# A change to a kernel

A Trainium2 kernel in raw Bass. Each change is traced through the code before it is run; then its result is given, and at the end why.

## The inputs

From the reference program:

~~~python
D_MODEL = 1024
BATCH = 1
SEQ = 256
DEPTH = 1
CHUNK = 64
LEFT_CHUNKS = 8
BAND = LEFT_CHUNKS + 1
ATTN_HEADS = 8
HEAD_DIM = 64
ATTN_WIDTH = ATTN_HEADS * HEAD_DIM
REL_MAX = 256
REL_SIZE = (CHUNK - 1) + REL_MAX + 1
SSM_WIDTH = D_MODEL // 2
SSM_GROUP = 16
SSM_GROUPS = SSM_WIDTH // SSM_GROUP
SSM_STATE = 64
DT_MIN = 0.001
DT_MAX = 0.1
N_BRANCHES = 2
IN_WIDTH = 3 * ATTN_WIDTH + SSM_WIDTH + N_BRANCHES * D_MODEL
N_EXPERTS = 32
TOP_K = 4
D_EXPERT = D_MODEL
SWIGLU_LIMIT = 7.0
SWIGLU_ALPHA = 1.702
EXPERT_BLOCK = 256
LN_EPS = 1e-5
DEEPNORM_ALPHA = (2 * DEPTH) ** 0.25
DEEPNORM_BETA = (8 * DEPTH) ** -0.25
NEG_INF = -1e30
kernel_name = "streaming_hybrid_relattn_s5_moe"
~~~

The reference program's inputs, by name, type and shape:

~~~text
x: float32 [1, 256, 1024]
ln_in_g: float32 [1024]
ln_in_b: float32 [1024]
w_in: float32 [1, 1024, 4096]
b_gate: float32 [1, 2048]
rel_bias: float32 [1, 8, 320]
lam_re: float32 [1, 32, 64]
lam_im: float32 [1, 32, 64]
log_dt: float32 [1, 32]
ssm_b_re: float32 [1, 32, 64, 16]
ssm_b_im: float32 [1, 32, 64, 16]
ssm_c_re: float32 [1, 32, 16, 64]
ssm_c_im: float32 [1, 32, 16, 64]
ssm_d: float32 [1, 512]
w_glu: float32 [1, 512, 1024]
w_up_attn: float32 [1, 512, 1024]
w_up_ssm: float32 [1, 512, 1024]
w_o: float32 [1, 1024, 1024]
ln1_g: float32 [1, 1024]
ln1_b: float32 [1, 1024]
router_w: float32 [1, 1024, 32]
router_b: float32 [1, 32]
w_gate_up: float32 [1, 32, 1024, 2048]
b_gate_up: float32 [1, 32, 2048]
w_down: float32 [1, 32, 1024, 1024]
b_down: float32 [1, 32, 1024]
ln2_g: float32 [1, 1024]
ln2_b: float32 [1, 1024]
~~~

## The kernel

This version passes the check below. Parts that the changes do not touch are left out, as marked.

~~~python
from contextlib import ExitStack
import numpy as np
import concourse.bass as bass
from concourse import mybir
F32 = mybir.dt.float32
I32 = mybir.dt.int32
U32 = mybir.dt.uint32
ALU = mybir.AluOpType
ACT = mybir.ActivationFunctionType
AX_X = mybir.AxisListType.X
P = 128
T = 256
TT = T // P
D = 1024
KD = D // P
# ... lines 16 to 23 left out
E = 32
TOPK = 4
CAP = 64
ROUNDS = T // CAP
# ... lines 28 to 31 left out
ALPHA = 2.0 ** 0.25
# ... lines 33 to 36 left out
FAR = 1000.0
# ... lines 38 to 40 left out
O_ID, O_UP, O_SLOT, O_TIME, O_MASK, O_ALPHA, O_END = 0, 128, 256, 384, 640, 642, 770
def trunk_and_moe(nc, x, w_in, w_glu, w_ua, w_us, w_o, w_gu, w_dn, rel_bias, router_w, router_b,
                  cols_d, bc_d, consts_d, lnrows_d, bgu_d, bdn_d, out):
    with ExitStack() as ctx:
        def sb(name, shape, dt=F32):
            return ctx.enter_context(nc.sbuf_tensor(name, shape, dt))
        def sem(name):
            return ctx.enter_context(nc.semaphore(name))
# ... lines 49 to 82 left out
        Gd = wide[:, 0:TT * P].rearrange("p (a e) -> p a e", a=TT)
# ... lines 84 to 92 left out
        rows = mid[:, 0:2048].rearrange("p (r d) -> p r d", r=2)
        actT = mid[:, 0:512].rearrange("p (k c) -> p k c", k=4)
        ysb = mid[:, 512:1024]
        Pm = mid[:, 1024:1280].rearrange("p (a s) -> p a s", a=TT)
# ... lines 97 to 99 left out
        ln2_rows = [hT_mem[:, 1024:2048], mid[:, 2048:3072]]
        attnT_m = sb("attnT", [P, 1024])
        attnT = attnT_m[:, :].rearrange("p (j t) -> p j t", j=KA)
        GTz = attnT_m[:, :].rearrange("p (a f t) -> p a f t", a=2, f=2)
        consts = sb("consts", [P, O_END])
        ident = consts[:, O_ID:O_ID + 128]
        upper = consts[:, O_UP:O_UP + 128]
        slots = consts[:, O_SLOT:O_SLOT + 128]
# ... lines 108 to 111 left out
        posx = sb("posx", [P, TT, ROUNDS * E + 2])
        gx = sb("gx", [P, TT, ROUNDS * E])
        decay = sb("decay", [P, ST])
        turn = sb("turn", [P, ST])
        stat = sb("stat", [P, TT, 2, 6])
        mv = sb("mv", [P, TT, 2])
        rstd = sb("rstd", [P, TT])
# ... lines 119 to 121 left out
        logits = sb("logits", [P, TT, E])
# ... lines 123 to 126 left out
        mask = sb("mask", [P, TT, E])
        rwb = sb("rwb", [P, E])
        cmax = sb("cmax", [P, 1])
        cint = sb("cint", [P, 1], I32)
        rw = posx[:, :, :].rearrange("p a e -> p (a e)")[:, 0:KD * E].rearrange("p (k e) -> p k e", k=KD)
        oneh = attnT_m[:, 256:512].rearrange("p (a k e) -> p a k e", a=TT, k=TOPK)
        oneg = attnT_m[:, 512:768].rearrange("p (a k e) -> p a k e", a=TT, k=TOPK)
        GdT = attnT_m[:, 768:1024]
        ones = sb("ones", [P, P])
        ps = [ctx.enter_context(nc.psum_tensor(f"ps{i}", [P, 512], F32)) for i in range(8)]
        psA, psB, psY, psM = ps[4], ps[5], ps[6], ps[7]
        x_in = [sem(f"x_in{i}") for i in range(TT)]
        const_in, cols_in, bc_in, relb_in, rb_in = (sem(n) for n in ("const_in", "cols_in", "bc_in", "relb_in", "rb_in"))
        rw_in, lnin_in, ln1_in, bgu_in, bdn_in, ln2_in = (sem(n) for n in ("rw_in", "lnin_in", "ln1_in", "bgu_in", "bdn_in", "ln2_in"))
        w_loaded = [sem(f"w_loaded{s}") for s in range(4)]
        gu_loaded = [[sem(f"gu_loaded{a}_{k}") for k in range(KD)] for a in range(2)]
        dn_loaded = [sem(f"dn_loaded{j}") for j in range(4)]
        vec_chain, act_chain, pool_chain = sem("vec_chain"), sem("act_chain"), sem("pool_chain")
        xhat_ready, hT_psum, hT_act, hT_vec = sem("xhat_ready"), sem("hT_psum"), sem("hT_act"), sem("hT_vec")
        dt_ready, lam_ready, decay_ready, turn_ready, sin_ready, coef_ready = (
            sem(n) for n in ("dt_ready", "lam_ready", "decay_ready", "turn_ready", "sin_ready", "coef_ready"))
        ang_ready, table_ready = sem("ang_ready"), sem("table_ready")
        bt_ready, ct_ready, h_ready = sem("bt_ready"), sem("ct_ready"), sem("h_ready")
        proj_done, proj_act, proj_vec = sem("proj_done"), sem("proj_act"), sem("proj_vec")
        bu_psum, bu_used, s_ready, y_psum, y_used = (sem(n) for n in ("bu_psum", "bu_used", "s_ready", "y_psum", "y_used"))
        glu_psum, glu_sig, glu_ready = sem("glu_psum"), sem("glu_sig"), sem("glu_ready")
        gelu_arg, gelu_sig, gelu_ready = sem("gelu_arg"), sem("gelu_sig"), sem("gelu_ready")
        score_psum, score_used, max_ready, exp_done, p_norm = (sem(n) for n in ("score_psum", "score_used", "max_ready", "exp_done", "p_norm"))
        pt_psum, pt_act, pt_vec, pv_psum, attn_ready = (sem(n) for n in ("pt_psum", "pt_act", "pt_vec", "pv_psum", "attn_ready"))
        mix_ready, wo_done, h1_ready, h1T_psum, h1T_act, h1T_vec = (sem(n) for n in ("mix_ready", "wo_done", "h1_ready", "h1T_psum", "h1T_act", "h1T_vec"))
        ln1_done = sem("ln1_done")
        logit_psum, top_ready, topexp, mask_ready, pos_psum, gd_ready, gdT_psum, gdT_ready = (
            sem(n) for n in ("logit_psum", "top_ready", "topexp", "mask_ready", "pos_psum", "gd_ready", "gdT_psum", "gdT_ready"))
        gd_zero, bdn_zero = sem("gd_zero"), sem("bdn_zero")
        gdT_used, var_ready, rstd_ready = sem("gdT_used"), sem("var_ready"), sem("rstd_ready")
        slots_ready, count_ready, pad_ready = sem("slots_ready"), sem("count_ready"), sem("pad_ready")
        gtz_zero = sem("gtz_zero")
        p_ready, gather_psum, xt_ready = sem("p_ready"), sem("gather_psum"), sem("xt_ready")
        sel_ready, gu_done, gu_used, dn_used = sem("sel_ready"), sem("gu_done"), sem("gu_used"), sem("dn_used")
        pg_ready, gt_psum, gt_ready = sem("pg_ready"), sem("gt_psum"), sem("gt_ready")
        xg_ready, ab_free, lin_ready, sig_ready, act_ready = (sem(n) for n in ("xg_ready", "ab_free", "lin_ready", "sig_ready", "act_ready"))
        at_psum, at_ready, y_ready = sem("at_psum"), sem("at_ready"), sem("y_ready")
        combined, out_ready, out_done = sem("combined"), sem("out_ready"), sem("out_done")
# ... lines 170 to 175 stand in the diff
        blocks += [w.rearrange("(k p) n -> p k n", p=P) for w in (w_glu, w_us, w_ua)]
        blocks += [w_o[:, c:c + 512].rearrange("(k p) n -> p k n", p=P) for c in (0, 512)]
        def bank_of(g):
            return ps[g % 2][:, 0:T]
        def read_by_act(g):
            return g < G_US
# ... lines 182 to 190 left out
        def _(sp):
            def load_block(i):
                if i >= 4:
                    sp.wait_ge(*used_up[i - 4])
# ... lines 195 to 197 left out
                for a in range(2):
                    ks = slice(a * nk // 2, (a + 1) * nk // 2)
                    sp.dma_start(dst[:, ks, :], src[:, ks, :]).then_inc(w_loaded[i % 4], 16)
            for tt in range(TT):
                sp.dma_start(h[:, tt, :], x[tt * P:(tt + 1) * P, :]).then_inc(x_in[tt], 16)
            load_block(0)
            sp.dma_start(bc_raw, bc_d).then_inc(bc_in, 16)
            for i in range(1, 4):
                load_block(i)
            for a in range(2):
                sp.dma_start(relb[CHUNK * a:CHUNK * a + CHUNK, :, :],
# ... lines 209 to 211 left out
            def load_gu(e, a, k):
                sp.dma_start(gu_ring[:, a, k, :], gu_src(e, k)).then_inc(gu_loaded[a][k], 16)
            def load_dn(e, j):
                sp.dma_start(dn_ring[:, 2 * j:2 * j + 2, :], dn_src(e, j)).then_inc(dn_loaded[j], 16)
            sp.wait_ge(pv_psum, 2)
            sp.wait_ge(glu_psum, 4)
# ... lines 218 to 221 left out
            sp.wait_ge(h_ready, 1)
            for r in range(2):
                sp.dma_start(rows[:, r, :], lnrows_d[2 + r:3 + r, :].to_broadcast([P, D])).then_inc(ln1_in, 16)
            load_gu(1, 1, 0)
            load_gu(1, 1, 1)
            sp.wait_ge(proj_done, G_UA)
            load_gu(0, 0, 2)
            load_gu(0, 0, 3)
            sp.wait_ge(proj_done, G_END)
            load_gu(0, 0, 4)
            load_gu(0, 0, 5)
            sp.wait_ge(mix_ready, KD)
            load_gu(1, 1, 6)
            load_gu(1, 1, 7)
            sp.wait_ge(wo_done, 3)
            load_gu(0, 0, 6)
            load_gu(0, 0, 7)
            sp.wait_ge(wo_done, 4)
            load_gu(0, 0, 1)
            load_gu(0, 0, 0)
            def gu_loads(n, e, a):
                for i, k in enumerate(K_ORDER):
                    if i % 2 == 0:
                        sp.wait_ge(gu_used, n * KD + (i + 2 - 2 * KD))
                    sp.dma_start(gu_ring[:, a, k, :],
                                 w_gu[bass.ds(e, 1), k * P:(k + 1) * P, :].rearrange("o p n -> (o p) n")).then_inc(gu_loaded[a][k], 16)
            def dn_loads(n, e):
                for i, j in enumerate(J_ORDER):
                    if i % 2 == 0:
                        sp.wait_ge(dn_used, n * 4 + (i + 2 - 4))
                    sp.dma_start(dn_ring[:, 2 * j:2 * j + 2, :],
                                 w_dn[bass.ds(e, 1), 2 * j * P:2 * (j + 1) * P, :].rearrange("o (k p) n -> p (o k) n", p=P)).then_inc(dn_loaded[j], 16)
            swap = PAIRS - 3
            with sp.Fori(1, swap) as it:
# ... lines 256 to 264 left out
            with sp.Fori(swap + 1, PAIRS) as it:
# ... lines 266 to 268 left out
            sp.wait_ge(count_ready, 1)
            fullest = sp.value_load(cint[0:1, 0:1], min_val=0, max_val=T)
            with sp.If(fullest > CAP):
                with sp.Fori(1, ROUNDS) as rnd:
                    with sp.Fori(0, PAIRS) as pair:
                        for a in range(2):
                            n, e = rnd * E + pair * 2 + a, pair * 2 + a
                            gu_loads(n, e, a)
                            dn_loads(n, e)
# ... lines 278 to 286 stand in the diff
            def link(ins):
                chain[0] += 1
                ins.then_inc(act_chain, 1)
                act.wait_ge(act_chain, chain[0])
            act.dma_start(cols[:, :], cols_d).then_inc(cols_in, 16)
            act.dma_start(consts[:, :], consts_d).then_inc(const_in, 16)
            act.dma_start(rwb[:, :], router_b.to_broadcast([P, E])).then_inc(rb_in, 16)
# ... lines 294 to 298 left out
            def tables(b):
# ... lines 300 to 303 left out
                act.activation(cosT[:, b], cosT[:, b], ACT.Copy, scale=-2.0, bias=1.0).then_inc(table_ready, 1)
# ... lines 305 to 312 left out
            def evac(g):
                act.wait_ge(proj_done, g + 1)
                src = bank_of(g)
                if g < G_Q:
                    ins = act.activation(uT[:, g - G_U, :], src, ACT.Copy)
                elif g < G_K:
                    ins = act.activation(QT[:, g - G_Q, :], src, ACT.Copy, scale=HD ** -0.5)
                elif g < G_V:
                    ins = act.activation(KT[:, g - G_K, :], src, ACT.Copy)
                elif g < G_GATE:
                    a, c = divmod(g - G_V, 2)
                    ins = act.activation(V[:, a, c * 256:(c + 1) * 256], src, ACT.Copy)
# ... lines 325 to 355 left out
            for i in (1, 3, 5):
                act.wait_ge(pt_psum, i + 1)
                dst = (PT0[:, 2 * i:2 * i + 2, :] if i < 4 else PT1[:, 4 * (i - 4):4 * (i - 4) + 4, :])
                act.activation(dst.rearrange("p h t -> p (h t)"), ps[2 + i][:, :], ACT.Copy).then_inc(pt_act, 1)
            for tt in range(TT):
                act.wait_ge(h1T_psum, 2 * tt + 2)
                act.activation(h1T[:, 4:8, tt * P:(tt + 1) * P], ps[2 * tt + 1][:, :].rearrange("p (k t) -> p k t", k=4), ACT.Copy).then_inc(h1T_act, 1)
# ... lines 363 to 373 stand in the diff
                    act.wait_ge(xg_ready, n + 1)
                    act.activation(sig, xg, ACT.Sigmoid, scale=SWALPHA).then_inc(sig_ready, 1)
                    if a == 1:
                        act.wait_ge(gather_psum, it * 2 + 3)
                        act.activation(XT[:, 0:4, :].rearrange("p k c -> p (k c)"), psM[:, :], ACT.Copy).then_inc(xt_ready, 1)
                    act.wait_ge(gt_psum, n + 2)
                    act.activation(GTz[0:64, a, 0, :], psY[0:64, 0:256], ACT.Copy).then_inc(gt_ready, 1)
                    act.activation(GTz[64:128, a, 1, :], psY[64:128, 0:256], ACT.Copy).then_inc(gt_ready, 1)
                    act.wait_ge(at_psum, n + 1)
                    act.activation(actT[:, :, :].rearrange("p k c -> p (k c)"), psY[:, :], ACT.Copy).then_inc(at_ready, 1)
                    if a == 1:
                        act.wait_ge(gather_psum, it * 2 + 4)
                        act.activation(XT[:, 4:8, :].rearrange("p k c -> p (k c)"), psA[:, :], ACT.Copy).then_inc(xt_ready, 1)
            with act.Fori(0, PAIRS) as it:
                pair_work(it)
            act.wait_ge(count_ready, 1)
            fullest = act.value_load(cint[0:1, 0:1], min_val=0, max_val=T)
            with act.If(fullest > CAP):
                with act.Fori(1, ROUNDS) as rnd:
# ... lines 393 to 397 left out
        def _(pool):
            chain = [0]
            def link(ins):
                chain[0] += 1
                ins.then_inc(pool_chain, 1)
                pool.wait_ge(pool_chain, chain[0])
            norms = [0]
            def inverse_deviation(tt):
                norms[0] += 1
                pool.wait_ge(var_ready, norms[0])
                pool.tensor_tensor(rstd[:, tt:tt + 1], mv[:, tt, 1:2], half_power[:, :], ALU.pow).then_inc(rstd_ready, 1)
            pool.memset(ones[:, :], 1.0).then_inc(pad_ready, 1)
# ... lines 410 to 425 left out
            link(pool.tensor_tensor(ctw[:, 0], ctw[:, 0], ctw[:, 1], ALU.subtract))
            link(pool.tensor_tensor(ctw[:, 2], ctw[:, 2], ctw[:, 3], ALU.add))
            for hf in range(2):
                q, c = slice(64 * hf, 64 * hf + 64), slice(GS * hf, GS * hf + GS)
                link(pool.tensor_copy(CT[q, 0, :, c], ctw[q, 0]))
                ins = pool.tensor_scalar(CT[q, 1, :, c], ctw[q, 2], -1.0, None, ALU.mult)
                if hf == 0:
# ... lines 433 to 435 left out
            for r in range(2):
                pool.dma_start(rows[:, r, :], lnrows_d[r:r + 1, :].to_broadcast([P, D])).then_inc(lnin_in, 16)
            pool.memset(bdn[E:2 * E, :], 0.0).then_inc(bdn_zero, 1)
            pool.memset(bdn[2 * E:P, :], 0.0).then_inc(bdn_zero, 1)
            pool.dma_start(bdn[0:E, :], bdn_d).then_inc(bdn_in, 16)
            pool.wait_ge(bdn_zero, 2)
            pool.wait_ge(lnin_in, 32)
            link(pool.tensor_tensor(h[:, :, :], h[:, :, :], rows[:, 0, :].unsqueeze(1).to_broadcast([P, TT, D]), ALU.mult))
# ... lines 444 to 450 stand in the diff
            def pair_work(it, pair):
                for a in range(2):
                    n, e = it * 2 + a, pair * 2 + a
                    pool.wait_ge(gu_done, n + 1)
                    picked = ident.rearrange("p (q e) -> p q e", q=4)[:, :, bass.ds(e, 1)].to_broadcast([P, 4, CAP])
                    pool.tensor_tensor(sel4[a], picked, ones[:, 0:CAP].unsqueeze(1).to_broadcast([P, 4, CAP]), ALU.mult).then_inc(sel_ready, 1)
# ... lines 457 to 459 left out
            pool.memset(GTz[0:64, :, 1, :], 0.0).then_inc(gtz_zero, 1)
            pool.wait_ge(gtz_zero, 1)
            pool.memset(GTz[64:128, :, 0, :], 0.0).then_inc(gtz_zero, 1)
            pool.wait_ge(gtz_zero, 2)
            for r in range(2):
                pool.dma_start(ln2_rows[r], lnrows_d[4 + r:5 + r, :].to_broadcast([P, D])).then_inc(ln2_in, 16)
            with pool.Fori(1, PAIRS) as it:
                pair_work(it, it)
            pool.wait_ge(count_ready, 1)
            fullest = pool.value_load(cint[0:1, 0:1], min_val=0, max_val=T)
            with pool.If(fullest > CAP):
                with pool.Fori(1, ROUNDS) as rnd:
# ... lines 472 to 477 left out
        @block.vector
        def _(dve):
            chain = [0]
            def link(ins):
                chain[0] += 1
# ... lines 483 to 516 stand in the diff
            dve.wait_ge(dt_ready, 1)
            dve.tensor_tensor(L(1), lre, L(0), ALU.mult).then_inc(lam_ready, 1)
            link(dve.tensor_tensor(L(2), lim, L(0), ALU.mult))
            link(dve.tensor_scalar(L(3), L(2), INV_2PI, None, ALU.mult))
            link(dve.tensor_scalar(L(4), L(3), MAGIC, -MAGIC, ALU.add, ALU.add))
            dve.tensor_tensor(turn[:, :], L(3), L(4), ALU.subtract).then_inc(turn_ready, 1)
            dve.wait_ge(turn_ready, 1)
            for k in (2, 3, 6, 7):
                dve.wait_ge(hT_psum, k // 2 + 1)
                dve.tensor_scalar(hT[:, k, :], ps[4 + k // 2][:, (k % 2) * T:(k % 2) * T + T], cols[:, C_G + k:C_G + k + 1],
                                  cols[:, C_B + k:C_B + k + 1], ALU.mult, ALU.add).then_inc(hT_vec, 1)
            def phases(b):
# ... lines 529 to 533 left out
                link(dve.tensor_scalar(tmp, ang, MAGIC, -MAGIC, ALU.add, ALU.add))
                dve.tensor_tensor(ang, ang, tmp, ALU.subtract).then_inc(ang_ready, 1)
# ... lines 536 to 541 left out
            link(dve.tensor_scalar(L(7), L(7), -2.0, 1.0, ALU.mult, ALU.add))
            link(dve.tensor_tensor(L(8), decay[:, :], L(7), ALU.mult))
            link(dve.tensor_scalar(L(8), L(8), 1.0, None, ALU.subtract))
# ... lines 545 to 547 left out
            link(dve.tensor_tensor(L(10), L(10), L(11), ALU.add))
            link(dve.reciprocal(L(10), L(10)))
            for o, (a1, b1, a2, b2, op) in ((12, (8, lre, 9, lim, ALU.add)), (13, (9, lre, 8, lim, ALU.subtract))):
# ... lines 551 to 557 left out
            def ssm_block(b):
# ... lines 559 to 561 left out
                for j in range(2):
                    v = slice(2 * j, 2 * j + 2)
# ... lines 564 to 568 left out
                    chain[0] += 2
                    dve.tensor_tensor(z_re[:, v], z_re[:, v], tmp_both[:, :, 1], ALU.add).then_inc(vec_chain, 1)
                    dve.tensor_tensor(z_im[:, v], z_im[:, v], tmp_both[:, :, 0], ALU.subtract).then_inc(vec_chain, 1)
                    dve.wait_ge(vec_chain, chain[0])
                for zz in (z_re, z_im):
                    for i in range(4):
                        n = 4 * b + i
                        dve.tensor_tensor_scan(zz[:, i], decay[:, n:n + 1].to_broadcast([P, T]), zz[:, i], 0.0,
                                               ALU.mult, ALU.add).then_inc(vec_chain, 1)
                        chain[0] += 1
                dve.wait_ge(vec_chain, chain[0])
                if b >= 1:
                    dve.wait_ge(y_psum, b)
                chain[0] += 2
                dve.tensor_tensor(s_re, z_re, cs, ALU.mult).then_inc(vec_chain, 1)
                dve.tensor_tensor(tmp, z_im, sn, ALU.mult).then_inc(vec_chain, 1)
                dve.wait_ge(vec_chain, chain[0])
                link(dve.tensor_tensor(s_re, s_re, tmp, ALU.subtract))
                chain[0] += 2
                dve.tensor_tensor(s_im, z_re, sn, ALU.mult).then_inc(vec_chain, 1)
                dve.tensor_tensor(tmp, z_im, cs, ALU.mult).then_inc(vec_chain, 1)
                dve.wait_ge(vec_chain, chain[0])
                dve.tensor_tensor(s_im, s_im, tmp, ALU.add).then_inc(s_ready, 1)
                dve.wait_ge(s_ready, b + 1)
            def y_block(b):
                dve.wait_ge(y_psum, b + 1)
                dve.scalar_tensor_tensor(out=uT[:, b, :], in0=uT[:, b, :], scalar=cols[:, C_D + b:C_D + b + 1],
                                         in1=ps[6 + b // 2][:, (b % 2) * 256:(b % 2) * 256 + 256], op0=ALU.mult, op1=ALU.add).then_inc(y_used, 1)
# ... lines 597 to 608 left out
            link(dve.tensor_scalar(gel, gel, GELU_A, 1.0, ALU.mult, ALU.add))
# ... lines 610 to 613 left out
            for a, Sx in ((1, S1), (0, S0)):
                for c in range(2):
                    nk = CHUNK * (2 * a + c + 1)
                    q = slice(64 * c, 64 * c + 64)
                    rev = slice(nk - 1, None, -1)
                    for half in range(2 * (a + 1)):
                        dve.wait_ge(score_psum, half // 2 + 1 if a else 3)
                        hs = 2 if a else 4
                        hh = slice(4 * (half // 2) + half % 2, 4 * (half // 2) + half % 2 + 2 * hs - 1, 2)
                        src = ps[2 + half] if a else ps[6 + half]
                        src = src[q, :].rearrange("p (h k) -> p h k", h=hs)[:, :, 0:nk]
                        dve.tensor_tensor(Sx[q, hh, 0:nk], src, relb[q, hh, rev], ALU.add).then_inc(score_used, 1)
            dve.wait_ge(score_used, 12)
            for a, Sx in ((0, S0), (1, S1)):
                link(dve.tensor_reduce(negmax[:, a, :], Sx, AX_X, ALU.max))
# ... lines 629 to 659 left out
            for n in range(8):
                dve.wait_ge(proj_done, G_UA + n + 1)
                if n >= 2:
                    dve.wait_ge(mix_ready, n - 1)
                dve.tensor_tensor(gel[:, n % 2, :], bank_of(G_UA + n), gatesT[:, n, :], ALU.mult).then_inc(proj_vec, 1)
                dve.wait_ge(proj_vec, 8 + n + 1)
# ... lines 666 to 674 stand in the diff
            def choose(a):
                dve.wait_ge(logit_psum, a + 1)
                link(dve.tensor_tensor(logits[:, a, :], ps[4 + a][:, 0:E], rwb[:, :], ALU.add))
                link(dve.max(top[:, a, :], logits[:, a, :]))
                link(dve.max_index(topi[:, a, :], top[:, a, :], logits[:, a, :]))
                chain[0] += 1
                dve.tensor_copy(topf[:, a, 0:7], topi[:, a, 0:7]).then_inc(vec_chain, 1)
                dve.tensor_scalar(topf[:, a, 7:8], top[:, a, 0:1], -1.0, None, ALU.mult).then_inc(top_ready, 1)
                dve.wait_ge(vec_chain, chain[0])
                link(dve.tensor_tensor(oneh[:, a], iota_e, topf[:, a, 0:TOPK].unsqueeze(2).to_broadcast([P, TOPK, E]), ALU.is_equal))
                dve.tensor_reduce(mask[:, a, :], oneh[:, a].rearrange("p k e -> p e k"), AX_X, ALU.add).then_inc(mask_ready, 1)
            def gates(a):
                dve.wait_ge(topexp, a + 1)
# ... lines 688 to 721 stand in the diff
            for r in range(ROUNDS):
                dve.tensor_copy(gx[:, :, r * E:(r + 1) * E], Gd[:, :, 0:E]).then_inc(slots_ready, 1)
            dve.memset(posx[:, :, ROUNDS * E:], -FAR).then_inc(slots_ready, 1)
            dve.wait_ge(slots_ready, 2 * ROUNDS)
            dve.wait_ge(count_ready, 1)
            dve.memset(cmax[:, :], 0.0).then_inc(ab_free, 1)
            def pair_work(it):
                for a in range(2):
                    n = it * 2 + a
                    dve.wait_ge(gt_psum, n + 1)
                    for tt in range(TT):
                        dve.tensor_scalar(PG[:, tt, :], slots, posx[:, tt, bass.ds(n, 1)], gx[:, tt, bass.ds(n, 1)],
                                          ALU.is_equal, ALU.mult).then_inc(pg_ready, 1)
                    if a == 0:
                        dve.wait_ge(gather_psum, it * 2 + 2)
                        next_rows(it + 1)
                    dve.wait_ge(gu_done, n + 3)
                    dve.tensor_scalar(xg, psA[:, :], LIMIT, None, ALU.min).then_inc(xg_ready, 1)
                    dve.tensor_scalar(xl, psB[:, :], LIMIT, -LIMIT, ALU.min, ALU.max).then_inc(ab_free, 1)
                    dve.wait_ge(xg_ready, n + 1)
                    dve.wait_ge(ab_free, n + 2)
                    dve.scalar_tensor_tensor(out=xl, in0=xl, scalar=1.0, in1=xg, op0=ALU.add, op1=ALU.mult).then_inc(lin_ready, 1)
# ... lines 744 to 746 left out
                    dve.wait_ge(dn_used, n * 4 + 4)
                    dve.tensor_copy(ysb, psY[:, :]).then_inc(y_ready, 1)
            with dve.Fori(0, PAIRS) as it:
                pair_work(it)
            fullest = dve.value_load(cint[0:1, 0:1], min_val=0, max_val=T)
            with dve.If(fullest > CAP):
# ... lines 753 to 771 stand in the diff
                        ins.then_inc(hT_psum, 1)
            def project(g, blk, nk, lhs, rhs):
                if g in (0, G_Q, G_K, G_V, G_GATE, G_GATE + 4, G_GATE + 8, G_GATE + 12, G_US, G_UA):
                    pe.wait_ge(w_loaded[blk % 4], 32 * (blk // 4 + 1))
                if g >= 2:
# ... lines 777 to 782 left out
            def from_h(g0, blk):
                wv = stream[blk % 4].rearrange("p (k n) -> p k n", k=KD)
                for j in range(4):
                    if g0 == G_V:
                        a, c = divmod(j, 2)
                        project(g0 + j, blk, KD, lambda k: hT[:, k, a * P:(a + 1) * P], lambda k: wv[:, k, c * 256:(c + 1) * 256])
                    else:
                        project(g0 + j, blk, KD, lambda k: wv[:, k, j * P:(j + 1) * P], lambda k: hT[:, k, :])
            def inputs_of_states(b):
# ... lines 792 to 796 left out
                for r in range(2):
                    for i in range(4):
                        q = slice(32 * i, 32 * i + 32)
# ... lines 800 to 802 left out
            def outputs_of_states(b):
# ... lines 804 to 808 left out
                for r, s in ((0, s_re), (1, s_im)):
                    for i in range(4):
                        ins = pe.matmul(ps[6 + b // 2][32 * i:32 * i + 32, (b % 2) * 256:(b % 2) * 256 + 256],
                                        CT[:, r, 4 * b + i, :], s[:, i, :], start=(r == 0), stop=(r == 1), skip_group_check=True)
# ... lines 813 to 829 left out
            def score(hd, q, nk, dst):
                c = slice(64 * (hd % 2), 64 * (hd % 2) + 64)
                return pe.matmul(dst, QT[c, hd // 2, q], KT[c, hd // 2, 0:nk], start=True, stop=True)
            for two in range(2):
                for hd in range(4 * two, 4 * two + 4):
                    c = hd // 2 % 2 * 256
                    ins = score(hd, slice(P, 2 * P), 256, ps[2 + 2 * two + hd % 2][:, c:c + 256])
                ins.then_inc(score_psum, 1)
            pe.wait_ge(y_used, 4)
            for hd in range(HEADS):
                ins = score(hd, slice(0, P), P, ps[6 + hd % 2][:, hd // 2 * P:hd // 2 * P + P])
# ... lines 841 to 845 left out
            for bank, c0 in ((4, AW), (2, 0)):
                for i in range(4):
                    for k in range(KA):
                        ins = pe.matmul(ps[bank + i // 2][:, (i % 2) * 256:(i % 2) * 256 + 256], wg[:, k, c0 + i * P:c0 + (i + 1) * P], uT[:, k, :],
                                        start=(k == 0), stop=(k == KA - 1), skip_group_check=True)
# ... lines 851 to 859 left out
            for i in range(4):
                for hd in (2 * i, 2 * i + 1):
                    c = (hd % 2) * 256
                    pe.transpose(ps[2 + i][:, c:c + P], S0[:, hd, :], ident)
                    ins = pe.transpose(ps[2 + i][:, c + P:c + 2 * P], S1[:, hd, 0:P], ident)
                ins.then_inc(pt_psum, 1)
            for i in range(2):
                for hd in range(4 * i, 4 * i + 4):
                    ins = pe.transpose(ps[6 + i][:, (hd % 4) * P:(hd % 4) * P + P], S1[:, hd, P:2 * P], ident)
# ... lines 869 to 873 left out
            for j in range(4):
                for hd in (2 * j, 2 * j + 1):
                    q = slice(64 * (hd % 2), 64 * (hd % 2) + 64)
                    o = ps[2 + j // 2][q, (j % 2) * 256:(j % 2) * 256 + 256]
                    pe.matmul(o, V[:, 0, hd * HD:(hd + 1) * HD], PT0[:, hd, :], start=True, stop=False, skip_group_check=True)
                    ins = pe.matmul(o[:, P:2 * P], V[:, 1, hd * HD:(hd + 1) * HD], PT1[:, hd, :], start=False, stop=True, skip_group_check=True)
# ... lines 880 to 884 left out
            wa = stream[B_UA % 4].rearrange("p (k n) -> p k n", k=KA)
            for n in range(8):
                project(G_UA + n, B_UA, KA, lambda k: wa[:, k, n * P:(n + 1) * P], lambda k: attnT[:, k, :])
            def out_projection(tt, hf, ks=range(KD)):
                blk = B_WO + hf
# ... lines 890 to 901 stand in the diff
            def route(tt):
                pe.wait_ge(h1T_act, tt + 1)
                pe.wait_ge(h1T_vec, tt + 1)
                for k in range(KD):
                    ins = pe.matmul(ps[4 + tt][:, 0:E], h1T[:, k, tt * P:(tt + 1) * P], rw[:, k, :], start=(k == 0), stop=(k == KD - 1))
                ins.then_inc(logit_psum, 1)
# ... lines 908 to 914 stand in the diff
            transpose_h1(0)
            out_projection(1, 1, range(4))
# ... lines 917 to 944 stand in the diff
                pe.wait_ge(bdn_zero, 2)
                for tt in range(TT):
                    for hf in range(2):
                        ins = pe.matmul(ps[2 * tt + hf][:, :], GdT[:, tt * P:(tt + 1) * P], bdn[:, hf * 512:(hf + 1) * 512],
                                        start=False, stop=False, skip_group_check=True)
                ins.then_inc(gdT_used, 1)
            pe.sem_inc(gu_done, 2)
            pe.sem_inc(gt_psum, 1)
            pe.wait_ge(bgu_in, 16)
            def combine(a, n):
                pe.wait_ge(y_ready, n + 1)
# ... lines 956 to 963 stand in the diff
                    if a == 0:
                        pe.wait_ge(xt_ready, it * 2 + 2)
                    pe.wait_ge(ab_free, n + 1)
                    for i, k in enumerate(K_ORDER):
                        pe.wait_ge(gu_loaded[a][k], it * 16 + 16)
                        for q in range(4):
                            bank, hf = (psA, psB)[q // 2], q % 2
# ... lines 971 to 976 stand in the diff
                        ins = pe.matmul(bank[64 * hf:64 * hf + 64, :], sel4[a][:, q, :], bgu, start=False, stop=True, skip_group_check=True)
                    ins.then_inc(gu_done, 1)
                    if first and a == 0:
                        start_sums(1)
                        bias_sums()
                    if a == 1:
                        if first:
# ... lines 984 to 986 left out
                    for tt in range(TT):
                        ins = pe.transpose(psY[:, tt * P:(tt + 1) * P], PG[:, tt, :], ident)
                    ins.then_inc(gt_psum, 1)
                    if a == 0:
                        pe.wait_ge(p_ready, it * 4 + 8)
                        pe.wait_ge(xt_ready, it * 2 + 2)
                        gather(0, psM)
                    pe.wait_ge(act_ready, n + 1)
                    pe.wait_ge(gt_ready, n * 2 + 2)
                    for j in range(4):
                        ins = pe.transpose(psY[:, j * P:(j + 1) * P], xl[:, j * P:(j + 1) * P], ident)
                    ins.then_inc(at_psum, 1)
                    if a == 1:
                        gather(1, psA)
                    pe.wait_ge(at_ready, n + 1)
                    for i, j in enumerate(J_ORDER):
                        pe.wait_ge(dn_loaded[j], n * 16 + 16)
                        for k in (2 * j, 2 * j + 1):
                            for hf in range(2):
                                ins = pe.matmul(psY[64 * hf:64 * hf + 64, :], actT[:, k % 4, CAP * (k // 4):CAP * (k // 4) + CAP],
                                                dn_ring[:, k, hf * 512:(hf + 1) * 512], start=(i == 0 and k % 2 == 0), stop=(i == 3 and k % 2 == 1), skip_group_check=True)
# ... lines 1008 to 1010 left out
            pair_work(0, first=True)
            with pe.Fori(1, PAIRS) as it:
                pair_work(it)
            fullest = pe.value_load(cint[0:1, 0:1], min_val=0, max_val=T)
            with pe.If(fullest > CAP):
                with pe.Fori(1, ROUNDS) as rnd:
# ... lines 1017 to 1020 left out
def _consts():
    c = np.zeros((P, O_END), np.float32)
    c[:, O_ID:O_ID + 128] = np.eye(P)
    c[:, O_ALPHA:O_ALPHA + 128] = np.eye(P) * ALPHA
    c[:, O_UP:O_UP + 128] = np.triu(np.ones((P, P)), 1)
    c[:, O_SLOT:O_SLOT + 128] = np.tile(np.arange(CAP), 2)[None]
# ... lines 1027 to 1029 left out
def kernel(**inputs):
# ... lines 1031 to 1042 left out
    arrays = {
# ... lines 1044 to 1048 left out
        "bgu": a["b_gate_up"][0].reshape(E, 4, 512).transpose(1, 0, 2).reshape(P, 512), "bdn": a["b_down"][0],
    }
    nc = bacc.Bacc("TRN2", target_bir_lowering=False, num_devices=1)
    ins, aps = {}, []
# ... lines 1053 to 1060 left out
~~~

## The check

Each version is built for the chip and then run in the instruction-level simulator with its race detector on. The run must end, and the outputs must be finite and agree with the reference within bounds. A version can fail by a data race, a semaphore race, a deadlock, NaN or inf, wrong values, a read of memory that it has not written, or a refusal by the build. The simulator fills memory that was never written with NaN and refuses most reads of bytes that still belong to an earlier tile.

## Change 1, to the kernel above

~~~diff
--- before.py
+++ after.py
@@ -170,6 +170,8 @@
         G_U, G_Q, G_K, G_V, G_GATE, G_US, G_UA, G_END = 0, 4, 8, 12, 16, 32, 40, 48
         B_GLU, B_US, B_UA, B_WO = 8, 9, 10, 11
         used_up = [(proj_done, g) for g in (4, 8, 12, 16, 20, 24, 28, 32)] + [(glu_psum, 4)]
+        def h_half(tt, i):
+            return h[:, tt, i * 512:(i + 1) * 512]
         def w_in_block(c0):
             return w_in[:, c0:c0 + 512].rearrange("(k p) n -> p k n", p=P)
         blocks = [w_in_block(c) for c in (1536, 0, 512, 1024, 2048, 2560, 3072, 3584)]
@@ -278,9 +280,10 @@
             with sp.Else():
                 sp.nop()
             for tt in range(TT):
-                sp.wait_ge(out_ready, tt + 1)
-                sp.dma_start(out[tt * P:(tt + 1) * P, :], h[:, tt, :]).then_inc(out_done, 16)
-            sp.wait_ge(out_done, 16 * TT)
+                for i in range(2):
+                    sp.wait_ge(out_ready, 2 * tt + i + 1)
+                    sp.dma_start(out[tt * P:(tt + 1) * P, i * 512:(i + 1) * 512], h_half(tt, i)).then_inc(out_done, 16)
+            sp.wait_ge(out_done, 2 * 16 * TT)
         @block.scalar
         def _(act):
             chain = [0]
@@ -363,11 +366,11 @@
                 act.wait_ge(top_ready, tt + 1)
                 act.activation(ex[:, tt, 0:TOPK], top[:, tt, 0:TOPK], ACT.Exp, bias=topf[:, tt, 7:8],
                                accum_out=ex[:, tt, 4:5]).then_inc(topexp, 1)
-            act.wait_ge(gdT_psum, TT)
-            act.activation(GdT, psB[:, 256:512], ACT.Copy).then_inc(gdT_ready, 1)
             for i, bank in ((0, psM), (1, psA)):
                 act.wait_ge(gather_psum, i + 1)
                 act.activation(XT[:, 4 * i:4 * i + 4, :].rearrange("p k c -> p (k c)"), bank[:, :], ACT.Copy).then_inc(xt_ready, 1)
+            act.wait_ge(gdT_psum, TT)
+            act.activation(GdT, psY[:, 0:256], ACT.Copy).then_inc(gdT_ready, 1)
             def pair_work(it):
                 for a in range(2):
                     n = it * 2 + a
@@ -444,7 +447,7 @@
             pool.tensor_tensor(h[:, :, :], h[:, :, :], rows[:, 1, :].unsqueeze(1).to_broadcast([P, TT, D]), ALU.add).then_inc(h_ready, 1)
             for tt in range(TT):
                 inverse_deviation(tt)
-            pool.wait_ge(ln1_done, TT)
+            pool.wait_ge(ln1_done, 2 * TT)
             pool.wait_ge(logit_psum, TT)
             pool.memset(Gd, 0.0).then_inc(gd_zero, 1)
             pool.dma_start(bgu, bgu_d).then_inc(bgu_in, 16)
@@ -483,34 +486,32 @@
                 ins.then_inc(vec_chain, 1)
                 dve.wait_ge(vec_chain, chain[0])
             norms = [0]
-            def norm_rows(tt, signal, gain=None, shift=None, halves=None):
-                halves = halves or [h[:, tt, i * 512:(i + 1) * 512] for i in range(2)]
-                for i in range(2):
-                    if signal is ln1_done:
-                        dve.wait_ge(wo_done, 2 * tt + i + 1)
-                        link(dve.scalar_tensor_tensor(out=halves[i], in0=halves[i], scalar=ALPHA, in1=ps[4 + 2 * tt + i][:, :],
-                                                      op0=ALU.mult, op1=ALU.add))
-                    chain[0] += 1
-                    dve.bn_stats(stat[:, tt, i, :], halves[i]).then_inc(vec_chain, 1)
+            def half_stats(tt, i, v):
+                chain[0] += 1
+                dve.bn_stats(stat[:, tt, i, :], v).then_inc(vec_chain, 1)
+            def norm_rows(tt, signal, halves, gain=None, shift=None):
                 dve.wait_ge(vec_chain, chain[0])
                 norms[0] += 1
                 link(dve.bn_aggr(mv[:, tt, :], stat[:, tt, :, :].rearrange("p a b -> p (a b)")))
                 dve.tensor_scalar(mv[:, tt, 1:2], mv[:, tt, 1:2], EPS, None, ALU.add).then_inc(var_ready, 1)
-                if gain is None:
-                    dve.wait_ge(rstd_ready, norms[0])
-                    dve.tensor_scalar(h[:, tt, :], h[:, tt, :], mv[:, tt, 0:1], rstd[:, tt:tt + 1], ALU.subtract, ALU.mult).then_inc(signal, 1)
-                else:
+                if gain is not None:
                     for i in range(2):
-                        v = slice(512 * i, 512 * i + 512)
                         chain[0] += 1
-                        dve.scalar_tensor_tensor(out=h[:, tt, v], in0=halves[i], scalar=mv[:, tt, 0:1], in1=gain[:, v],
+                        dve.scalar_tensor_tensor(out=h_half(tt, i), in0=halves[i], scalar=mv[:, tt, 0:1], in1=gain[:, i * 512:(i + 1) * 512],
                                                  op0=ALU.subtract, op1=ALU.mult).then_inc(vec_chain, 1)
                     dve.wait_ge(vec_chain, chain[0])
-                    dve.wait_ge(rstd_ready, norms[0])
-                    dve.scalar_tensor_tensor(out=h[:, tt, :], in0=h[:, tt, :], scalar=rstd[:, tt:tt + 1], in1=shift, op0=ALU.mult, op1=ALU.add).then_inc(signal, 1)
+                dve.wait_ge(rstd_ready, norms[0])
+                for i in range(2):
+                    if gain is None:
+                        dve.tensor_scalar(h_half(tt, i), halves[i], mv[:, tt, 0:1], rstd[:, tt:tt + 1], ALU.subtract, ALU.mult).then_inc(signal, 1)
+                    else:
+                        dve.scalar_tensor_tensor(out=h_half(tt, i), in0=h_half(tt, i), scalar=rstd[:, tt:tt + 1], in1=shift[:, i * 512:(i + 1) * 512],
+                                                 op0=ALU.mult, op1=ALU.add).then_inc(signal, 1)
             for tt in range(TT):
                 dve.wait_ge(x_in[tt], 16)
-                norm_rows(tt, xhat_ready)
+                for i in range(2):
+                    half_stats(tt, i, h_half(tt, i))
+                norm_rows(tt, xhat_ready, [h_half(tt, i) for i in range(2)])
             L = lambda i: lamw[:, i, :]
             lre, lim = cols[:, C_RE:C_RE + ST], cols[:, C_IM:C_IM + ST]
             dve.wait_ge(cols_in, 16)
@@ -666,9 +667,14 @@
                 dve.tensor_tensor(mixT[:, n, :], mixT[:, n, :], gel[:, n % 2, :], ALU.add).then_inc(mix_ready, 1)
             dve.wait_ge(h_ready, 1)
             dve.wait_ge(ln1_in, 32)
+            def residual(tt, i):
+                dve.wait_ge(wo_done, 2 * tt + i + 1)
+                link(dve.scalar_tensor_tensor(out=h_half(tt, i), in0=h_half(tt, i), scalar=ALPHA, in1=ps[4 + 2 * tt + i][:, :],
+                                              op0=ALU.mult, op1=ALU.add))
+                half_stats(tt, i, h_half(tt, i))
             def new_h(tt):
-                norm_rows(tt, ln1_done, rows[:, 0, :], rows[:, 1, :])
-                dve.wait_ge(ln1_done, tt + 1)
+                norm_rows(tt, ln1_done, [h_half(tt, i) for i in range(2)], rows[:, 0, :], rows[:, 1, :])
+                dve.wait_ge(ln1_done, 2 * tt + 2)
                 dve.wait_ge(h1T_psum, 2 * tt + 1)
                 dve.tensor_copy(h1T[:, 0:4, tt * P:(tt + 1) * P], ps[2 * tt][:, :].rearrange("p (k t) -> p k t", k=4)).then_inc(h1T_vec, 1)
             iota_e = times[:, 0:E].unsqueeze(1).to_broadcast([P, TOPK, E])
@@ -688,34 +694,39 @@
                 link(dve.reciprocal(ex[:, a, 5:6], ex[:, a, 4:5]))
                 link(dve.tensor_scalar(ex[:, a, 0:TOPK], ex[:, a, 0:TOPK], ex[:, a, 5:6], None, ALU.mult))
                 link(dve.tensor_tensor(oneg[:, a], oneh[:, a], ex[:, a, 0:TOPK].unsqueeze(2).to_broadcast([P, TOPK, E]), ALU.mult))
+            def first_slots(tt):
+                dve.wait_ge(mask_ready, tt + 1)
+                dve.wait_ge(pos_psum, tt + 1)
+                link(dve.scalar_tensor_tensor(out=logits[:, tt, :], in0=mask[:, tt, :], scalar=FAR,
+                                              in1=ps[6][:, tt * E:(tt + 1) * E], op0=ALU.mult, op1=ALU.add))
+                link(dve.tensor_scalar(posx[:, tt, 0:E], logits[:, tt, :], -FAR, None, ALU.add))
+                for a in range(2):
+                    dve.tensor_scalar(Pm[:, tt, CAP * a:CAP * a + CAP], slots[:, 0:CAP], posx[:, tt, a:a + 1], None, ALU.is_equal).then_inc(p_ready, 1)
+            residual(0, 0)
+            residual(0, 1)
             new_h(0)
+            residual(1, 0)
             dve.wait_ge(rb_in, 16)
             choose(0)
+            residual(1, 1)
+            new_h(1)
             gates(0)
-            new_h(1)
+            dve.wait_ge(logit_psum, TT)
+            first_slots(0)
             choose(1)
+            first_slots(1)
+            dve.wait_ge(pos_psum, TT + 1)
+            link(dve.tensor_reduce(cmax[:, :], ps[6][:, 2 * E:3 * E], AX_X, ALU.max))
+            dve.tensor_copy(cint[:, :], cmax[:, :]).then_inc(count_ready, 1)
             gates(1)
             dve.wait_ge(gd_zero, 1)
             for a in range(TT):
                 dve.tensor_reduce(Gd[:, a, 0:E], oneg[:, a].rearrange("p k e -> p e k"), AX_X, ALU.add).then_inc(gd_ready, 1)
-            dve.wait_ge(mask_ready, TT)
-            dve.wait_ge(pos_psum, 1)
-            for a in range(TT):
-                chain[0] += 1
-                dve.scalar_tensor_tensor(out=logits[:, a, :], in0=mask[:, a, :], scalar=FAR,
-                                         in1=ps[6][:, a * E:(a + 1) * E], op0=ALU.mult, op1=ALU.add).then_inc(vec_chain, 1)
-            dve.wait_ge(vec_chain, chain[0])
-            link(dve.tensor_scalar(posx[:, :, 0:E], logits[:, :, :], -FAR, None, ALU.add))
             def next_rows(it_next):
                 for tt in range(TT):
                     for a in range(2):
                         where = posx[:, tt, bass.ds(it_next * 2 + a, 1)]
                         dve.tensor_scalar(Pm[:, tt, CAP * a:CAP * a + CAP], slots[:, 0:CAP], where, None, ALU.is_equal).then_inc(p_ready, 1)
-            for tt in range(TT):
-                for a in range(2):
-                    dve.tensor_scalar(Pm[:, tt, CAP * a:CAP * a + CAP], slots[:, 0:CAP], posx[:, tt, a:a + 1], None, ALU.is_equal).then_inc(p_ready, 1)
-            link(dve.tensor_reduce(cmax[:, :], ps[6][:, 2 * E:3 * E], AX_X, ALU.max))
-            dve.tensor_copy(cint[:, :], cmax[:, :]).then_inc(count_ready, 1)
             for r in range(1, ROUNDS):
                 dve.tensor_scalar(posx[:, :, r * E:(r + 1) * E], logits[:, :, :], -FAR - CAP * r, None, ALU.add).then_inc(slots_ready, 1)
             dve.wait_ge(gd_ready, TT)
@@ -753,19 +764,23 @@
                 with dve.Fori(1, ROUNDS) as rnd:
                     with dve.Fori(0, PAIRS) as pair:
                         pair_work(rnd * PAIRS + pair)
-                dve.wait_ge(combined, 2 * E * ROUNDS)
+                dve.wait_ge(combined, 4 * E * ROUNDS)
             with dve.Else():
                 dve.nop()
             dve.wait_ge(ln2_in, 32)
             for tt in range(TT):
-                dve.wait_ge(combined, 2 * E - 1 + tt)
-                norm_rows(tt, out_ready, ln2_rows[0], ln2_rows[1], [ps[2 * tt + i][:, :] for i in range(2)])
+                sums = [ps[2 * tt + i][:, :] for i in range(2)]
+                for i in range(2):
+                    dve.wait_ge(combined, 4 * (E - 1) + 2 * tt + i + 1)
+                    half_stats(tt, i, sums[i])
+                norm_rows(tt, out_ready, sums, ln2_rows[0], ln2_rows[1])
         @block.tensor
         def _(pe):
             pe.wait_ge(const_in, 16)
             for tt in range(TT):
-                pe.wait_ge(xhat_ready, tt + 1)
                 for k in range(KD):
+                    if k % 4 == 0:
+                        pe.wait_ge(xhat_ready, 2 * tt + k // 4 + 1)
                     c = (k % 2) * 256 + tt * P
                     ins = pe.transpose(ps[4 + k // 2][:, c:c + P], h[:, tt, k * P:(k + 1) * P], ident)
                     if tt == TT - 1 and k % 2:
@@ -890,12 +905,15 @@
                 pe.wait_ge(w_loaded[blk % 4], 32 * (blk // 4 + 1))
                 wo = stream[blk % 4].rearrange("p (k n) -> p k n", k=KD)
                 for k in ks:
+                    if tt == 0 and hf == 0:
+                        pe.wait_ge(mix_ready, k + 1)
                     ins = pe.matmul(ps[4 + 2 * tt + hf][:, :], mixT[:, k, tt * P:(tt + 1) * P], wo[:, k, :], start=(k == 0), stop=(k == KD - 1))
                 if k == KD - 1:
                     ins.then_inc(wo_done, 1)
             def transpose_h1(tt):
-                pe.wait_ge(ln1_done, tt + 1)
                 for k in range(KD):
+                    if k % 4 == 0:
+                        pe.wait_ge(ln1_done, 2 * tt + k // 4 + 1)
                     ins = pe.transpose(ps[2 * tt + k // 4][:, (k % 4) * P:(k % 4) * P + P], h[:, tt, k * P:(k + 1) * P], ident)
                     if k % 4 == 3:
                         ins.then_inc(h1T_psum, 1)
@@ -908,7 +926,6 @@
             def start_sums(tt):
                 for hf in range(2):
                     pe.matmul(ps[2 * tt + hf][:, :], alpha_id, h[:, tt, hf * 512:(hf + 1) * 512], start=True, stop=False, skip_group_check=True)
-            pe.wait_ge(mix_ready, KD)
             out_projection(0, 0)
             out_projection(0, 1)
             out_projection(1, 0)
@@ -917,28 +934,35 @@
             pe.wait_ge(rw_in, 16)
             route(0)
             out_projection(1, 1, range(4, KD))
+            pe.wait_ge(mask_ready, 1)
+            pe.wait_ge(pad_ready, 1)
+            pe.matmul(ps[6][:, 0:E], upper, mask[:, 0, :], start=True, stop=True, skip_group_check=True).then_inc(pos_psum, 1)
+            pe.matmul(ps[6][:, E:2 * E], ones[:, :], mask[:, 0, :], start=True, stop=False, skip_group_check=True)
+            pe.matmul(ps[6][:, 2 * E:3 * E], ones[:, :], mask[:, 0, :], start=True, stop=False, skip_group_check=True)
             start_sums(0)
             transpose_h1(1)
             route(1)
-            pe.wait_ge(mask_ready, TT)
-            pe.wait_ge(pad_ready, 1)
-            pe.matmul(ps[6][:, 0:E], upper, mask[:, 0, :], start=True, stop=True)
-            pe.matmul(ps[6][:, E:2 * E], ones[:, :], mask[:, 0, :], start=True, stop=False)
-            pe.matmul(ps[6][:, E:2 * E], upper, mask[:, 1, :], start=False, stop=True)
-            pe.matmul(ps[6][:, 2 * E:3 * E], ones[:, :], mask[:, 0, :], start=True, stop=False)
-            pe.matmul(ps[6][:, 2 * E:3 * E], ones[:, :], mask[:, 1, :], start=False, stop=True).then_inc(pos_psum, 1)
-            def gather(i, bank):
+            def gather(i, bank, tiles=range(TT)):
                 for k in range(4 * i, 4 * i + 4):
-                    for tt in range(TT):
+                    for tt in tiles:
                         ins = pe.matmul(bank[:, (k % 4) * P:(k % 4) * P + P], h[:, tt, k * P:(k + 1) * P], Pm[:, tt, :],
                                         start=(tt == 0), stop=(tt == TT - 1), skip_group_check=True)
-                ins.then_inc(gather_psum, 1)
-            pe.wait_ge(gd_ready, TT)
-            for tt in range(TT):
-                pe.transpose(psB[:, 256 + tt * P:256 + (tt + 1) * P], Gd[:, tt, :], ident).then_inc(gdT_psum, 1)
+                if TT - 1 in tiles:
+                    ins.then_inc(gather_psum, 1)
+            pe.wait_ge(p_ready, 2)
+            gather(0, psM, [0])
+            gather(1, psA, [0])
+            pe.wait_ge(mask_ready, 2)
+            pe.matmul(ps[6][:, E:2 * E], upper, mask[:, 1, :], start=False, stop=True, skip_group_check=True).then_inc(pos_psum, 1)
+            pe.matmul(ps[6][:, 2 * E:3 * E], ones[:, :], mask[:, 1, :], start=False, stop=True, skip_group_check=True).then_inc(pos_psum, 1)
             pe.wait_ge(p_ready, 4)
-            gather(0, psM)
-            gather(1, psA)
+            gather(0, psM, [1])
+            gather(1, psA, [1])
+            def transpose_gates():
+                pe.wait_ge(gd_ready, TT)
+                pe.wait_ge(count_ready, 1)
+                for tt in range(TT):
+                    pe.transpose(psY[:, tt * P:(tt + 1) * P], Gd[:, tt, :], ident).then_inc(gdT_psum, 1)
             def bias_sums():
                 pe.wait_ge(gdT_ready, 1)
                 pe.wait_ge(bdn_in, 16)
@@ -956,8 +980,7 @@
                 pe.wait_ge(gt_ready, n * 2 + 2)
                 for tt in range(TT):
                     for hf in range(2):
-                        ins = pe.matmul(ps[2 * tt + hf][:, :], GTz[:, a, hf, tt * P:(tt + 1) * P], ysb, start=False, stop=False, skip_group_check=True)
-                    ins.then_inc(combined, 1)
+                        pe.matmul(ps[2 * tt + hf][:, :], GTz[:, a, hf, tt * P:(tt + 1) * P], ysb, start=False, stop=False, skip_group_check=True).then_inc(combined, 1)
             def pair_work(it, first=False):
                 for a in range(2):
                     n = it * 2 + a
@@ -971,6 +994,8 @@
                             ins = pe.matmul(bank[64 * hf:64 * hf + 64, :], XT[:, k, CAP * a:CAP * a + CAP], gu_ring[:, a, k, q * 512:(q + 1) * 512],
                                             start=(i == 0), stop=False, skip_group_check=True)
                         ins.then_inc(gu_used, 1)
+                    if first and a == 0:
+                        transpose_gates()
                     pe.wait_ge(sel_ready, n + 1)
                     for q in range(4):
                         bank, hf = (psA, psB)[q // 2], q % 2
~~~

### Trace

1. The hunks, in order.
- `h_half(tt, i)` names half rows of `h`.
- SP stores half rows: `out_ready` targets 1..4, `out_done` target 64.
- ACT evacuates `GdT` after the two `XT` copies, from `psY[:, 0:256]` instead of `psB`.
- Pool waits for `ln1_done` 4.
- `norm_rows` is split into `half_stats` and half-row outputs, each incrementing `signal`.
- `residual` is separated from `new_h`.
- DVE gets `first_slots`, a new call order, and an earlier `cmax`/`cint`.
- The final norm waits on `combined` per bank.
- PE waits for `xhat_ready`, `mix_ready` and `ln1_done` at finer grain.
- Position matmuls in `ps[6]` and `gather` into `psM`/`psA` are split by token tile; Gd transposes go to `psY`.
- `combine` increments per half; `transpose_gates` runs inside the first pair.

2. Counts of the half-row signals. `xhat_ready` reaches 4; PE waits for 1, 2, 3, 4 at k = 0 and 4 of each tile. `ln1_done` reaches 4; Pool waits for 4, and `transpose_h1(1)` waits for 3 then 4. `out_ready` reaches 4, and four stores of 16 give `out_done` 64 = 2*16*2. These agree.

3. Final sums. `combine` adds 4 per expert. The last expert is number 31, so the waits are 124+1, 124+2, 124+3, 124+4, matching the order tt0/hf0 through tt1/hf1. Overflow rounds total `4 * E * ROUNDS`. DVE reads `ps[0]` while PE writes `ps[1]`: different banks. This closes.

4. Does the new DVE/PE order stall? PE finishes three output projections and then needs `ln1_done` 1, which `new_h(0)` supplies after `wo_done` 2. `residual(1, 0)` needs `wo_done` 3, which precedes. `choose(0)` needs `route(0)`. PE completes `out_projection(1, 1)` before waiting for `mask_ready` 1, and `residual(1, 1)` follows `choose(0)`. `new_h(1)` meets `transpose_h1(1)`. `gates(0)` now comes after `new_h(1)`; the ACT stream runs both h1T copies before `topexp`, so this order fits. `first_slots(0)` gives the `p_ready` 2 for which PE waits, `choose(1)` gives `mask_ready` 2, then `pos_psum` 2 and `p_ready` 4. No cycle.

5. Does `first_slots(0)` overwrite weights still in use? `rw` is a view of the first 256 flat columns of `posx`, and `posx[:, 0, 0:32]` lies in it. `route(1)` reads `rw`. The line `dve.wait_ge(logit_psum, TT)` follows the last of those matmuls, so it closes. That wait also covers the three tile-0 matmuls in `ps[6]`, since matmuls complete in program order (TensorE page of the Trainium skill). `Pm` lies in `mid[:, 1024:1280]`, inside `rows[:, 1, :]`; its last reader, `new_h(1)`, has been waited for with `ln1_done` 4.

6. Banks before reuse. PE first writes positions in `ps[6]` after `mask_ready` 1; DVE's linked read of `ps[6]` in `residual(1, 0)` precedes `choose(0)`. `psM` = `ps[7]` and `psA` = `ps[4]` are written after `p_ready` 2, which follows `residual(1, 1)` and the logits read of `choose(0)`. `psY` = `ps[6]` receives Gd transposes after `count_ready`, which follows the linked `cmax` read. ACT's copy follows `gdT_psum` 2. PE's next use of `psY` lies after `bias_sums`, which waits for `gdT_ready`. These close.

7. Position matmuls and their accumulation bits. The tile-0 part issues, in `ps[6]`:
- columns 0:32, start True;
- columns 32:64, `ones` by `mask[:, 0]`, start True, stop False;
- columns 64:96, `ones` by `mask[:, 0]`, start True, stop False.

What does the third start do to the second group? The Trainium skill's PSUM page states that a first matmul clears the written bits of the whole 2 KiB bank over the quadrants it writes, keeping the data. All three cover 128 partitions, so columns 32:64 now have clear bits. Later `pe.matmul(ps[6][:, E:2 * E], upper, mask[:, 1, :], start=False` finds them clear and overwrites. The tile-0 counts vanish from tile-1 positions. Columns 64:96 were started last, so their sum is kept. The removed code finished columns 32:64 before starting 64:96.

8. The effect in numbers. If an expert has 10 tokens in tile 0 and 12 in tile 1, tile 1 should take slots 10..21; it takes 0..11 instead. Two tokens then share a slot, so the gathered row is their sum and the expert output is given to both.

9. The same question for `gather(0, psM, [0])`. k = 0, 1, 2, 3 each write 128 columns with start True. After k = 3 only columns 384:512 have set bits. `gather(0, psM, [1])` has start False: k = 0, 1, 2 overwrite and only k = 3 adds. Tile 0's contribution to `XT` is lost for k 0..2, and in `psA` for k 4..6. `skip_group_check=True` does not restore a bit. In `pair_work` both tiles run within each k, so this loss hits the first pair, while step 7 affects every expert.

10. Could something stop the run sooner? `first_slots(1)` reads `ps[6][:, E:2 * E]` after `pos_psum` 2, while the next PE instruction writes `ps[6][:, 2 * E:3 * E]` and only then increments to 3. Nothing orders that write against the read: same bank, disjoint columns. The page counts this as a collision if the two overlap in time. With one short matmul immediately behind the increment, the overlap is possible rather than certain.

11. Remaining places. In `out_projection(0, 0)`, waiting per k for `mix_ready` k+1 matches DVE's per-n increments, and the later projections follow in PE order. The new operands are float32 on DVE and PE with legal memories.

12. Weighing. The lost partial sums of steps 7 and 9 occur on every schedule and produce finite wrong values. The bank overlap of step 10 is a second, schedule-dependent fault that a bank-level detector might report first. The forecast is wrong values, with a data race as the nearest alternative.

Verdict before the run: it gives wrong values (chance of passing: 7 in 100).

### Result

The version failed with a data race.

~~~text
PsumBankConflict: PSUM bank conflict (core 0): DVE READ(ps6) and the earlier PE WRITE(ps6) both use PSUM bank 6, partitions 0-31, and nothing orders them: the earlier instruction is PE instruction #567 and engine DVE is only synchronized with PE instructions through #566.
Prior Instruction I-2601 :  PE Matmult out=[dt.float32@ps6_set+64:[[512, 128], [1, 32]]] in=[dt.float32@mask_set+32:[[64, 128], [1, 32]], dt.float32@ones_set:[[128, 128], [1, 128]]] start_tensor_calc=False stop_tensor_calc=True tile_size=(128, 128) tile_position=(0, 0)  update:S[pos_psum]++1
Current Instruction I-1598 : DVE TensorScalarPtr wait:S[pos_psum]>=2 out=[dt.float32@logits_set+32:[[64, 128], [1, 32]]] in=[dt.float32@mask_set+32:[[64, 128], [1, 32]], 1000, dt.float32@ps6_set+32:[[512, 128], [1, 32]]] op0=AluOpType.mult reverse0=False op1=AluOpType.add reverse1=False apply_transpose=False is_tensor_scalar_addr=False is_scalar_tensor_tensor=True is_tensor_tensor_scan=False negate_second_output=False  update:S[vec_chain]++1
~~~

## Trying a fix

Step 10: PE #567 (I-2601) writes ps6+64 as DVE I-1598 reads ps6+32 on pos_psum>=2. The increment to 2 must follow both matmuls, which also makes the wait for 3 redundant. Steps 7 and 9 hold too: each bank needs one start.

~~~diff
--- before.py
+++ after.py
@@ -716,5 +716,4 @@
             choose(1)
             first_slots(1)
-            dve.wait_ge(pos_psum, TT + 1)
             link(dve.tensor_reduce(cmax[:, :], ps[6][:, 2 * E:3 * E], AX_X, ALU.max))
             dve.tensor_copy(cint[:, :], cmax[:, :]).then_inc(count_ready, 1)
@@ -938,6 +937,6 @@
             pe.wait_ge(pad_ready, 1)
             pe.matmul(ps[6][:, 0:E], upper, mask[:, 0, :], start=True, stop=True, skip_group_check=True).then_inc(pos_psum, 1)
-            pe.matmul(ps[6][:, E:2 * E], ones[:, :], mask[:, 0, :], start=True, stop=False, skip_group_check=True)
-            pe.matmul(ps[6][:, 2 * E:3 * E], ones[:, :], mask[:, 0, :], start=True, stop=False, skip_group_check=True)
+            pe.matmul(ps[6][:, E:2 * E], ones[:, :], mask[:, 0, :], start=False, stop=False, skip_group_check=True)
+            pe.matmul(ps[6][:, 2 * E:3 * E], ones[:, :], mask[:, 0, :], start=False, stop=False, skip_group_check=True)
             start_sums(0)
             transpose_h1(1)
@@ -947,5 +946,5 @@
                     for tt in tiles:
                         ins = pe.matmul(bank[:, (k % 4) * P:(k % 4) * P + P], h[:, tt, k * P:(k + 1) * P], Pm[:, tt, :],
-                                        start=(tt == 0), stop=(tt == TT - 1), skip_group_check=True)
+                                        start=(tt == 0 and k % 4 == 0), stop=(tt == TT - 1), skip_group_check=True)
                 if TT - 1 in tiles:
                     ins.then_inc(gather_psum, 1)
@@ -954,5 +953,5 @@
             gather(1, psA, [0])
             pe.wait_ge(mask_ready, 2)
-            pe.matmul(ps[6][:, E:2 * E], upper, mask[:, 1, :], start=False, stop=True, skip_group_check=True).then_inc(pos_psum, 1)
+            pe.matmul(ps[6][:, E:2 * E], upper, mask[:, 1, :], start=False, stop=True, skip_group_check=True)
             pe.matmul(ps[6][:, 2 * E:3 * E], ones[:, :], mask[:, 1, :], start=False, stop=True, skip_group_check=True).then_inc(pos_psum, 1)
             pe.wait_ge(p_ready, 4)
~~~

pos_psum now reaches 2 only after the last ps[6] matmul, so both DVE reads follow it. One start per bank clears all stale bits; later column groups overwrite once and then add, so tile 0 survives in ps[6], psM and psA. Totals of pos_psum, p_ready and gather_psum fit their waits. The remaining risk is memory shared in left-out lines, since the XT copies now run before gd_ready, and a fault later in the run. Chance of passing: 82 in 100.

The patched version passed the check.

The run confirms that the order closes; the patched version was not run on a chip. The patch cures the fault: the second `pos_psum` increment now follows both tile-1 matmuls. The `start` hunks were not tested alone. The forecast's "the last ps[6] matmul" is the last position matmul: the `dn_ring` matmuls write `psY`, which is `ps[6]`, later.

## Why change 1 failed

The rule, from the Trainium skill's PSUM page and the check's message, goes by bank and partitions: disjoint columns do not separate a DVE read from a PE write. Before the change, the single `pos_psum` increment stood on the last of five matmuls, so every DVE read of the positions and counts followed all of them.

A chip could be harmed as well. The PSUM page says that an overlapping PE write and DVE read on one bank and quadrant raise PSUM_COLLISION and mostly return wrong data. Whether these two overlap in time was not run.

The trace in hindsight. Step 10 found the reported pair, but called it "possible rather than certain", and step 12 put wrong values first. That weighed physical overlap. The check has a race detector, for which a missing order is enough. It objects at the DVE read, while wrong outputs are compared only after the run ends.

Steps 7 and 9 describe a real second fault by the PSUM page, but its effect was not run. The patched version lacks it: of the position matmuls in `ps[6]` only the one into columns 0:32 has `start=True`, and `gather` starts only at `tt == 0 and k % 4 == 0`.

Step 4 gives a false reason for `gates(0)`: the exponential that raises `topexp` stands in the same loop over `tt` as the h1T copy, so ACT runs copy 0, exponential 0, copy 1, exponential 1. The order still closes, since `choose(0)` has raised `top_ready` to 1 before `new_h(1)`.

Step 8 is loose: with 10 and 12 tokens, ten slots are shared, and for experts 0 and 1 the loss in step 9 makes the gathered row a plain sum only at k = 3 and 7.

To carry over. When one completion signal for a PSUM bank is split into several, check for each early reader which PE instruction behind its increment still writes that bank in a 32-partition quadrant that the reader uses, even in other columns, with nothing else ordering the two. Rank such an unordered pair ahead of wrong values, since the detector needs no overlap in time.
